# A change to a kernel

A Trainium2 kernel in raw Bass. Each change is traced through the code before it is run; then its result is given, and at the end why.

## The inputs

From the reference program:

~~~python
D_MODEL = 1024
BATCH = 1
SEQ = 256
DEPTH = 1
HEAD_DIM = 64
Q_BLOCK = 128
RMS_EPS = 1e-6
NEG_INF = -1e30
FORCE_SCORE = 1e9
N_BUCKETS = 32
BUCKET_EXACT = 16
BUCKET_MAX_DIST = 2048
A_HEADS = 4
A_CMP_LEN = 32
A_CMP_STRIDE = 16
A_PHI_HIDDEN = 128
A_SEL_BLOCK = 64
A_SEL_TOPK = 16
A_WINDOW = 512
B_GROUPS = ((128, 1), (512, 4), (2048, 16))
B_HEADS_PER_GROUP = 2
B_HEADS = B_HEADS_PER_GROUP * len(B_GROUPS)
C_HEADS = 4
D_HEADS = 4
D_Q_LORA = 256
D_KV_LORA = 128
D_NOPE = 64
D_ROPE = 32
D_VDIM = 64
ROPE_THETA = 10000.0
D_FF = 2816
FFN_CONV_WIDTH = 3
N_BRANCHES = 4
IN_SPLITS = (
    A_HEADS * HEAD_DIM,
    6 * HEAD_DIM,
    3 * A_HEADS,
    3 * B_HEADS * HEAD_DIM,
    3 * C_HEADS * HEAD_DIM,
    C_HEADS,
    D_Q_LORA,
    D_KV_LORA,
    D_ROPE,
)
D_IN = sum(IN_SPLITS)
A_OUT = A_HEADS * HEAD_DIM
B_OUT = B_HEADS_PER_GROUP * HEAD_DIM
C_OUT = C_HEADS * HEAD_DIM
D_OUT = D_HEADS * D_VDIM
DEPTH_2 = 2
CHUNK = 64
N_MEM = 256
EPS = 1e-6
IDX_HEADS = 8
def setup_inputs(seed=0):
    out = dict(first_inputs(seed))
    for name, value in second_inputs(seed + 1).items():
        if name != "x":
            out[name + "_2"] = value
    return out
def setup_inputs(seed=0):
    import zlib
    import numpy as np
    out = dict(_drawn_inputs(seed))
    spreads = {}
    factors = {'mla_q_norm': 3.219,
     'l0_ffn1_norm_2': 7.658,
     'l0_mix_norm_2': 3.895,
     'l0_a_q_norm_2': 8.0,
     'l0_a_k_norm_2': 8.0,
     'l0_idx_k_norm_2': 6.261,
     'l0_b_q_norm_2': 8.0,
     'l0_b_k_norm_2': 8.0,
     'l0_b_lq1_2': 8.0,
     'l0_b_lk1_2': 8.0,
     'l0_b_lq2_2': 21.416,
     'l0_b_subln_2': 8.0,
     'l0_mem_norm_2': 8.0,
     'l0_mem_src_norm_2': 8.0,
     'l0_mem_q_norm_2': 8.0,
     'l0_mem_k_norm_2': 8.0,
     'l0_ffn2_norm_2': 8.0,
     'l1_ffn1_norm_2': 8.0,
     'l1_mix_norm_2': 8.0,
     'l1_c_q_norm_2': 8.0,
     'l1_c_k_norm_2': 8.0,
     'l1_c_rel_bias_2': 4.272,
     'l1_mem_norm_2': 8.0,
     'l1_mem_src_norm_2': 8.0,
     'l1_mem_q_norm_2': 8.0,
     'l1_mem_k_norm_2': 8.0,
     'l1_ffn2_norm_2': 32.293,
     'l0_b_lk2_2': 8.0}
    for name, (base, spread) in spreads.items():
        noise = np.random.default_rng([zlib.crc32(name.encode()), seed]).standard_normal(out[name].shape)
        drawn = base * np.exp(spread * noise) if base else spread * noise
        out[name] = jnp.asarray(drawn.astype(out[name].dtype))
    for name, factor in factors.items():
        out[name] = (out[name] * factor).astype(out[name].dtype)
    return out
~~~

## The kernel

This version passes the check below. Parts that the changes do not touch are left out, as marked.

~~~python
import math
import numpy as np
import concourse.bass as bass
from concourse import mybir
F32 = mybir.dt.float32
F32R = mybir.dt.float32r
ACT = mybir.ActivationFunctionType
ALU = mybir.AluOpType
AX = mybir.AxisListType
P = 128
S = 256
NB = S // P
D = 1024
KT = D // P
DH = 64
FF = 2816
FT = FF // P
EPS = 1e-6
NEG = -1e30
TAKEN = -3e38
HALF = 512
# ... lines 22 to 24 left out
TOE = 384
# ... lines 26 to 37 left out
class Columns:
    def __init__(self, **widths):
        self.at, self.n = {}, 0
        for name, w in widths.items():
            self.at[name] = (self.n, w)
            self.n += w
# ... lines 44 to 48 left out
PARAM = Columns(mla_q=2, mla_kv=1, a_q=1, a_k=1, idx_k=1, b_q=1, b_k=1, subln=1, c_q=1, c_k=1,
                mq0=1, mk0=1, mq1=1, mk1=1, conv_w=3 * 2 * FT, conv_b=2 * FT, cmp_pos=32,
                gains=14 * KT, w2k=P, w2v=DH, lam=4 * DH, f_bias=4, rel=10, t5=12)
ROWS = ["attn_pre", "ffn_pre", "attn_post", "ffn_post", "l0_ffn1", "l0_mix", "l0_src", "l0_mem", "l0_ffn2",
# ... lines 53 to 84 left out
class Matrix:
    def __init__(self, first, count, width):
        self.first, self.count, self.width = first, count, width
        self.per = SLOT // width
        self.slots = -(-count // self.per)
    def slot(self, i):
        return self.first + i // self.per
# ... lines 92 to 95 left out
def by_chunk(w, width, chunks=None):
# ... lines 97 to 102 left out
def first_in_columns():
    h64 = lambda base, i: list(range(base + 64 * i, base + 64 * i + 64))
    a_q, kv, b, c = 0, 256, 652, 1804
# ... lines 106 to 115 left out
    rows = (h64(kv, 3) + h64(kv, 5) + list(range(640, 652)) + list(range(b + 768, b + 1152))
            + list(range(c + 512, c + 768)) + list(range(2572, 2576)) + list(range(2576, 2992)))
# ... lines 118 to 122 left out
def stream_plan():
    plan = [("in_t", 15 * KT, P), ("in_n", 3 * KT, HALF), ("mla", 3, HALF), ("phi", 32, P)]
    for i in range(4):
        plan += [(f"gate{i}", 2 * KT, HALF), (f"branch{i}", 2 if i == 1 else 4, HALF)]
    plan += [("w_o", 2 * KT, HALF), ("up", FT * 2 * KT, P), ("down", 2 * FT, HALF)]
# ... lines 128 to 137 stand in the diff
        out[name] = Matrix(first, count, width)
        first += out[name].slots
    return out, first
def pack_stream(x):
    plan, slots = stream_plan()
# ... lines 143 to 147 left out
    tiles, rows = first_in_columns()
# ... lines 149 to 160 left out
    for layer in range(2):
# ... lines 162 to 172 left out
            pieces["even_out"] = by_tile(g("w_out"), HALF)
        else:
            pieces["odd"] = by_chunk(g("w_in"), HALF)
            pieces["odd_out"] = by_tile(g("w_out"), HALF)
    for name, m in plan.items():
        assert len(pieces[name]) == m.count, name
        for i, piece in enumerate(pieces[name]):
# ... lines 180 to 192 left out
    for layer in range(2):
# ... lines 194 to 212 left out
def pack_band_bias(x):
    table = x["l1_c_rel_bias_2"]
    return np.ascontiguousarray(table[511 - np.arange(TOE)].T)
NAMES = ["squares_ready", "sums_ready", "means_ready", "roots_ready", "rows_scaled", "tiles_turned",
         "turned_by_act", "turned_by_dve", "highs_ready", "banks_filled", "drained_by_act", "drained_by_dve",
# ... lines 218 to 224 stand in the diff
    def __call__(self, instruction):
        self.n += 1
        instruction.then_inc(self.sem, 1)
        self.engine.wait_ge(self.sem, self.n)
class Core:
    def __init__(self, nc, stream):
        self.nc = nc
        self.plan, self.slots = stream_plan()
# ... lines 233 to 243 left out
        self.xh = t("xh", [P, KT, S], F32R)
        self.xl = t("xl", [P, KT, S], F32R)
# ... lines 246 to 252 left out
        turned = self.top
# ... lines 254 to 267 left out
        self.gain = t("gain", [P, 2, D])
        self.inv = t("inv", [P, 8])
# ... lines 270 to 272 left out
        self.param = t("param", [P, PARAM.n])
# ... lines 274 to 278 left out
        self.ident = CONST(self.const, "ident")
        self.products = self.u[:, 1, 2600:3368].rearrange("p (b g h d) -> p b g h d", b=NB, g=3, h=2)
        self.bank = [nc.alloc_psum_tensor(f"bank{i}", [P, HALF], F32) for i in range(8)]
        sem = nc.alloc_semaphore
# ... lines 283 to 289 stand in the diff
    def tile(self, name, shape, dtype=F32):
        size = int(np.prod(shape[1:])) * 4
        out = self.nc.alloc_sbuf_tensor_at(name, shape, dtype, offset=self.top)
# ... lines 293 to 297 left out
    def split_high(self, act, last):
        for n in range(self.act_next, min(last + LEAD, self.slots - 1) + 1):
            act.wait_ge(self.slot_loaded[n % RING], 16 * (n // RING + 1))
            act.activation(self.high[:, n % RING, :], self.raw[:, n % RING, :], ACT.Copy).then_inc(self.high_split, 1)
            self.act_next = n + 1
    def split_low(self, dve, last):
        for n in range(self.dve_next, min(last + LEAD, self.slots - 1) + 1):
            dve.wait_ge(self.high_split, n + 1)
            if n in self.unsplit:
                dve.drain().then_inc(self.low_split, 1)
                self.dve_next = n + 1
                continue
            dve.tensor_tensor(self.low[:, n % RING, :], self.raw[:, n % RING, :],
                              self.high[:, n % RING, :].bitcast(F32), ALU.subtract).then_inc(self.low_split, 1)
            self.dve_next = n + 1
    def piece(self, pe, m, i, width=None):
        if i % m.per == 0:
            pe.wait_ge(self.low_split, m.slot(i) + 1)
        at, r = m.offset(i), m.slot(i) % RING
        cut = slice(at, at + (width or m.width))
        return self.high[:, r, cut], self.low[:, r, cut]
    def release(self, instruction, m, i):
        if m.ends_slot(i):
            instruction.then_inc(self.slot_used, 1)
    def finish_output(self, instruction, m, i, s):
        instruction.then_inc(self.slot_used if m.ends_slot(i) else s["banks_filled"], 1)
    def wait_output(self, engine, m, i, s, others):
        if m.ends_slot(i):
            engine.wait_ge(self.slot_used, m.slot(i) + 1)
        else:
            engine.wait_ge(s["banks_filled"], others)
def mm3(pe, out, left, right, start, stop):
    (lh, ll), (rh, rl) = left, right
    pe.matmul(out, lh, rh, start=start, stop=False)
    pe.matmul(out, lh, rl, start=False, stop=False)
    return pe.matmul(out, ll, rh, start=False, stop=stop)
def mm(pe, out, left, right, start, stop):
    return pe.matmul(out, left, right, start=start, stop=stop)
# ... lines 336 to 338 left out
class Stage:
    def __init__(self, core):
        self.core = core
    def tensor(self, pe, s):
        pass
    def scalar(self, act, s):
        pass
    def vector(self, dve, s):
        pass
    def gpsimd(self, pool, s):
        pass
class Setup(Stage):
    def __init__(self, core, dram):
        super().__init__(core)
        self.dram = dram
        self.table = core.u[:, 0, 0:TABLE.n]
    def loads(self):
        c, dram = self.core, self.dram
        return [(c.const[:, :], dram["const"]), (c.param[:, :], dram["param"]), (self.table, dram["table"]),
                (c.h[:, :, :], dram["x"].rearrange("(b p) d -> p b d", p=P))]
    def tensor(self, pe, s):
        c = self.core
        pe.wait_ge(c.first_loaded, 16 * len(self.loads()))
        mm(pe, c.bank[0][0:10, 0:TOE], PARAM(c.param, "rel")[0:32], TABLE(self.table, "hot_rel")[0:32],
           True, True).then_inc(s["out_ready"], 1)
        mm(pe, c.bank[1][0:12, 0:TOE], PARAM(c.param, "t5")[0:32], TABLE(self.table, "hot_t5")[0:32],
           True, True).then_inc(s["out_ready"], 1)
    def scalar(self, act, s):
        self.core.split_high(act, 0)
    def vector(self, dve, s):
        c = self.core
        c.split_low(dve, 0)
        dve.wait_ge(s["out_ready"], 2)
        dve.tensor_tensor(c.small_rows[0:10, 0, :], c.bank[0][0:10, 0:TOE], TABLE(self.table, "rel_mask")[0:10],
                          ALU.add).then_inc(s["out_taken"], 1)
        dve.tensor_copy(c.small_rows[0:12, 1, :], c.bank[1][0:12, 0:TOE]).then_inc(s["out_taken"], 1)
class Loads:
    def __init__(self, *pairs):
        self.pairs = pairs
    def start(self, core, pool):
        for dst, src in self.pairs:
            pool.dma_start(dst, src).then_inc(core.loaded, 16)
            core.loads += 1
    def finish(self, core, pool):
        pool.wait_ge(core.loaded, 16 * core.loads)
# ... lines 384 to 388 left out
class Turn(Stage):
    def __init__(self, core, batches, base=0):
        super().__init__(core)
        self.base, self.batches = base, []
# ... lines 393 to 410 left out
        return sum(engine in b for b in self.by[:g + 1])
# ... lines 412 to 414 left out
        for g, need, sources, width, kind, dst, gain in self.batches[n][1]:
# ... lines 416 to 425 left out
    def square_rows(self, act, s, n):
        c = self.core
        segments, _, cols = self.batches[n]
        for i, src, factor, at in segments:
# ... lines 430 to 433 left out
            act.activation(sq, src, ACT.Square).then_inc(s["squares_ready"], 1)
# ... lines 435 to 438 left out
        for g, need, sources, width, kind, dst, gain in self.batches[n][1]:
# ... lines 440 to 452 left out
        for i, src, factor, at in segments:
# ... lines 454 to 459 left out
        for i, src, factor, at in segments:
# ... lines 461 to 467 left out
        for i, src, factor, at in segments:
# ... lines 469 to 475 left out
        for g, need, sources, width, kind, dst, gain in self.batches[n][1]:
# ... lines 477 to 492 left out
    def tensor(self, pe, s):
        for n in range(len(self.batches)):
            self.turn_rows(pe, s, n)
    def scalar(self, act, s):
        for n in range(len(self.batches)):
            self.square_rows(act, s, n)
            self.copy_high(act, s, n)
    def vector(self, dve, s):
        step = Steps(dve, s["dve_step"])
        for n in range(len(self.batches)):
            self.scale_rows(dve, s, n, step)
            self.copy_low(dve, s, n)
class Source:
    def __init__(self, core, rows, dst, tiles=KT, gain=None, norm=False, base=2):
        self.core, self.rows, self.dst, self.tiles, self.norm = core, rows, dst, tiles, norm
        self.banks = {0: (0, 1, 2, 3), 4: (4, 5, 6, 7), 2: (4, 5, 6, 7, 2, 3)}[base]
        n = ROWS.index(gain) * KT if gain else None
        self.gain = PARAM(core.param, "gains")[:, n:n + KT] if gain else None
    def bank(self, k):
        return self.core.bank[self.banks[k % len(self.banks)]][:, 0:S]
    def tensor(self, pe, s, first=0, end=KT):
        for k in range(first, min(end, self.tiles)):
            if k >= len(self.banks):
                pe.wait_ge(s["low_turned"], k - len(self.banks) + 1)
            for b in range(NB):
                last = pe.transpose(self.bank(k)[:, b * P:(b + 1) * P], self.rows[:, b, k * P:(k + 1) * P],
                                    self.core.ident)
            last.then_inc(s["rows_turned"], 1)
# ... lines 521 to 557 left out
        dve.tensor_scalar(c.inv[:, 0:2], c.inv[:, 0:2], 1.0 / D, EPS, ALU.mult, ALU.add).then_inc(s["norm_means"], 1)
# ... lines 559 to 561 left out
        dve.tensor_scalar(c.inv[:, 4:6], c.inv[:, 2:4], factor, None, ALU.mult).then_inc(s["scaled_ready"], 1)
# ... lines 563 to 568 left out
        dve.tensor_copy(c.inv_row[:, :], c.bank[7][:, 0:S]).then_inc(s["row_ready"], 1)
        dve.wait_ge(s["row_ready"], 1)
class ProjectTurned(Stage):
    def __init__(self, core, name, tiles, source, dram, loads):
        super().__init__(core)
        self.dram = dram
        self.m, self.tiles, self.source, self.loads = core.plan[name], tiles, source, loads
        self.last = [(t + 1) * KT - 1 for t in range(tiles)]
        self.others = [sum(not self.m.ends_slot(i) for i in self.last[:t + 1]) for t in range(tiles)]
    def gpsimd(self, pool, s):
        c = self.core
        for rows, n, heads in (("rel_rows", 0, 10), ("t5_rows", 1, 12)):
            pool.dma_start(self.dram[rows], c.small_rows[0:heads, n, :]).then_inc(c.bounced, 16)
        pool.wait_ge(c.bounced, 32)
        self.loads.start(c, pool)
        self.loads.finish(c, pool)
# ... lines 585 to 599 left out
    def scalar(self, act, s):
        self.source.scalar(act, s)
        self.core.split_high(act, self.m.slot(self.last[-1]))
    def vector(self, dve, s):
        c = self.core
        self.source.vector(dve, s, row=True)
        for t in range(self.tiles):
            c.split_low(dve, self.m.slot(self.last[t]))
            if t == 0:
                self.source.take_row(dve, s)
            c.wait_output(dve, self.m, self.last[t], s, self.others[t])
            dve.tensor_tensor(c.t[:, t, :], c.bank[t % 4][:, 0:S], c.inv_row[:, :], ALU.mult)\
               .then_inc(s["drained_by_dve"], 1)
class Project(Stage):
    def __init__(self, core, x, jobs, loads=None, source=None, scale=False, batches=None,
                 masked=0):
        super().__init__(core)
        self.masked = masked
        self.source, self.scale = source, scale
        self.x, self.jobs, self.loads = x, jobs, loads
        self.turn = Turn(core, batches or [None] * len(jobs), base=4)
        ends = [j[0].ends_slot(j[1] + len(j[2]) - 1) for j in jobs]
        self.others = [sum(not e for e in ends[:n + 1]) for n in range(len(jobs))]
    def gpsimd(self, pool, s):
        if self.masked:
            pool.memset(self.core.bias[0:DH, 0:self.masked, S - DH:S], NEG)
        if self.loads:
            self.loads.start(self.core, pool)
            self.loads.finish(self.core, pool)
# ... lines 629 to 633 left out
        xh, xl = self.x
        if self.source:
            self.source.tensor(pe, s)
        for n, (m, i0, kts, width, dst) in enumerate(self.jobs):
# ... lines 638 to 662 left out
        for n, (m, i0, kts, width, dst) in enumerate(self.jobs):
# ... lines 664 to 675 left out
        step = Steps(dve, s["dve_step"])
        if self.source:
            self.source.vector(dve, s)
        for n, (m, i0, kts, width, dst) in enumerate(self.jobs):
# ... lines 680 to 694 left out
    def __init__(self, core, name, x, kts, factor=1.0, gain=None, loads=None, source=None):
        super().__init__(core)
        self.source = source
        self.m, self.x, self.kts, self.factor, self.gain, self.loads = core.plan[name], x, kts, factor, gain, loads
    def gpsimd(self, pool, s):
        if self.loads:
            self.loads.start(self.core, pool)
            self.loads.finish(self.core, pool)
    def tensor(self, pe, s):
        c, m = self.core, self.m
        xh, xl = self.x
# ... lines 706 to 742 left out
        step = Steps(dve, s["sum_step"])
# ... lines 744 to 762 left out
class Ffn(Residual):
    def __init__(self, core, up, down, source, factor=1.0, gain=None, conv=False, loads=None):
        super().__init__(core, down, (core.hh, core.hl), FT, factor, gain, loads)
        self.up, self.conv, self.rows = core.plan[up], conv, source
        work = core.square[:, :, :].rearrange("p a b -> p (a b)")
        part = lambda at, n, w: work[:, at:at + n * w].rearrange("p (n w) -> p n w", n=n)
        self.product = part(0, 2, S)
        self.silu = part(2 * S, 3, S)
        self.mixed = part(2 * S, 3, HALF)
        self.scaled_in = part(2 * S + 3 * HALF, 2, HALF)
# ... lines 773 to 793 left out
    def scalar(self, act, s):
# ... lines 795 to 800 left out
        for step in range(FT + 1 + late):
# ... lines 802 to 818 left out
            if 0 <= step - late - 1 < FT:
                f = step - late - 1
                act.wait_ge(s["gates_ready"], f + 1)
                act.activation(c.hh[:, f, :], self.product[:, f % 2, :], ACT.Copy).then_inc(s["highs_ready"], 1)
        Residual.scalar(self, act, s)
    def vector(self, dve, s):
        c = self.core
        self.rows.vector(dve, s, self.factor, row=True)
# ... lines 827 to 830 left out
        for step in range(FT + 2 + late):
            if step < FT:
                f = step
                dve.wait_ge(c.slot_used, self.up.first + f + 1)
# ... lines 835 to 845 left out
                else:
                    if f >= 3:
                        dve.wait_ge(s["gates_ready"], f - 2)
                    dve.tensor_tensor(self.silu[:, f % 3, :], ps[:, 0:S], row, ALU.mult).then_inc(s["convolved"], 1)
            if self.conv and 0 <= step - 1 < FT:
                f = step - 1
                dve.wait_ge(s["scores_ready"], f + 1)
                for j in (1, 0):
                    back = 2 - j
                    for part, col in ((0, f), (1, FT + f)):
                        if j == 0:
                            dve.wait_ge(s["dve_step"], 2 * f + 1 + part)
# ... lines 858 to 864 left out
            if 0 <= step - late - 1 < FT:
# ... lines 866 to 871 left out
                dve.tensor_tensor(self.product[:, f % 2, :], gate, value, ALU.mult).then_inc(s["gates_ready"], 1)
# ... lines 873 to 880 left out
class Merge(Stage):
    TILES = ((0, 1), (2,), (3, 4), (5, 6))
    def __init__(self, core):
        super().__init__(core)
        self.source = Source(core, core.o, (core.oh, core.ol), 7, base=4)
# ... lines 886 to 916 left out
    def scalar(self, act, s):
        c = self.core
        for n in range(4):
            gate = c.plan[f"gate{n}"]
            for half in range(2):
# ... lines 922 to 928 left out
                act.wait_ge(c.slot_used, gate.first + 2 * half + 2)
                for b in range(NB):
# ... lines 931 to 933 left out
                    act.activation(c.square[:, q // 2, (q % 2) * HALF:(q % 2 + 1) * HALF], c.bank[q][:, :],
                                   ACT.Sigmoid, scale=c.inv[:, 2 + b:3 + b]).then_inc(s["gates_ready"], 1)
    def vector(self, dve, s):
        c = self.core
        step = Steps(dve, s["dve_step"])
        for n in range(4):
            gate = c.plan[f"gate{n}"]
            for half in range(2):
# ... lines 942 to 946 left out
                if half == 0:
                    c.split_low(dve, gate.first + gate.slots)
                    dve.wait_ge(c.slot_used, gate.first + gate.slots + 1)
                for b in range(NB):
# ... lines 951 to 954 left out
                    if n == 0:
                        dve.tensor_tensor(out, g, c.bank[4 + q][:, :], ALU.mult).then_inc(s["out_taken"], 1)
                    else:
# ... lines 958 to 972 stand in the diff
            self.loads.start(self.core, pool)
            self.loads.finish(self.core, pool)
# ... lines 975 to 977 left out
        bank = self.core.bank[self.SCORE_BANKS[i % 3]]
        return bank[:, :].rearrange("p (n k) -> p n k", n=2)[:, 0:u.n, 0:u.nk]
    def tensor(self, pe, s):
        c, units = self.core, self.units
        def score(i):
            u = units[i]
            if i >= 3:
                pe.wait_ge(s["logits_ready" if units[i - 3].bias is not None else "probs_ready"], i - 2)
# ... lines 986 to 989 left out
        def turn(i):
# ... lines 991 to 1014 left out
        for i in range(len(units) + 1):
            if i < len(units):
                turn(i)
            if i + 3 < len(units):
# ... lines 1019 to 1024 stand in the diff
        def exp(i):
            u = units[i]
            act.wait_ge(s["logits_ready"], i + 1)
            if i >= 4:
                act.wait_ge(s["probs_turned"], i - 3)
            for j in range(u.n):
                dst = c.prob[:, i % 4, j, 0:u.nk]
                src, scale = (dst, 1.0) if u.bias is not None else (self.scores(i)[:, j, :], u.scale)
                col = u.cols.start + j * (u.cols.step or 1)
                last = act.activation(dst, src, ACT.Exp, bias=c.nmax[:, col:col + 1],
                                      scale=scale, accum_out=c.den[:, col:col + 1])
            last.then_inc(s["probs_ready"], 1)
        exp(0)
        for i, u in enumerate(units):
# ... lines 1039 to 1041 left out
            if i >= 2:
                act.wait_ge(s["out_ready"], i - 1)
            size, tiles = u.parts[0], u.n * len(u.parts)
# ... lines 1045 to 1050 stand in the diff
        def logits(i):
            u = units[i]
            dve.wait_ge(s["scores_ready"], i + 1)
# ... lines 1054 to 1075 left out
        for i in range(len(units) + 2):
            if i + 2 < len(units):
                logits(i + 2)
            if self.select and i < 8 and i % 2 == 0:
# ... lines 1080 to 1085 stand in the diff
        step(dve.reciprocal(r, core.den[:, u.cols]))
        if factor is not None:
            step(dve.tensor_tensor(r, r, factor, ALU.mult))
        if not add:
            return dve.tensor_tensor(dst, ps, r.unsqueeze(2).to_broadcast([P, u.n, u.dv]), ALU.mult)
        for j in range(u.n):
            col = u.cols.start + j * (u.cols.step or 1)
            last = dve.scalar_tensor_tensor(dst[:, j, :], ps[:, j, :], core.rden[:, col:col + 1], dst[:, j, :],
# ... lines 1094 to 1098 left out
class Compress(Stage):
    def __init__(self, core):
# ... lines 1101 to 1122 left out
    def tensor(self, pe, s):
# ... lines 1124 to 1130 left out
        mm(pe, c.bank[2][:, 4:8], upto, self.lf[:, 1, :], False, True).then_inc(s["scores_ready"], 1)
# ... lines 1132 to 1140 left out
        mm(pe, c.bank[6][0:16, 0:DH], self.g[:, 1, :], PARAM(c.param, "w2v"), True, True).then_inc(s["out_ready"], 1)
    def scalar(self, act, s):
        c = self.core
        step = Steps(act, s["act_step"])
        act.wait_ge(s["sums_ready"], 1)
        step(act.activation(self.t2, self.t1, ACT.Abs))
        step(act.activation(self.t2, self.t2, ACT.Exp, scale=-1.0))
# ... lines 1148 to 1152 left out
        act.wait_ge(c.slot_used, self.m.first + self.m.slots)
        act.activation(self.g, c.bank[0][:, 0:32].rearrange("p (a c) -> p a c", a=2), ACT.Gelu_apprx_tanh)\
           .then_inc(s["gates_ready"], 1)
    def vector(self, dve, s):
        c = self.core
        step = Steps(dve, s["dve_step"])
        step(dve.memset(c.xn[:, 1, :], 0.0))
        for rows, at in ((slice(0, DH), 0), (slice(DH, P), 16)):
            tok = c.t[rows, 4, :].rearrange("p (c l) -> p l c", l=16)
            pos = PARAM(c.param, "cmp_pos")[rows]
            for part in range(2):
                cut = slice(16 * part, 16 * part + 16)
                last = dve.tensor_tensor(self.x[rows, cut, at:at + 15], tok[:, :, part:part + 15],
# ... lines 1166 to 1168 left out
        for b in range(NB):
            last = dve.tensor_tensor(self.t1[:, b, :], c.u[:, b, 780:784], bias, ALU.add)
# ... lines 1171 to 1195 left out
class Rope(Turn):
    def __init__(self, core, groups, q, kv, rope, k):
        super().__init__(core, [((), groups)])
        self.q, self.kv, self.rope, self.k = q, kv, rope, k
    def vector(self, dve, s):
        c = self.core
        step = Steps(dve, s["dve_step"])
        for b in range(NB):
# ... lines 1204 to 1207 left out
            kv = self.kv(b).rearrange("p (h d) -> p h d", h=4)
# ... lines 1209 to 1222 left out
class Dilated(Stage):
    def __init__(self, core, kept_products, base):
# ... lines 1225 to 1234 left out
    def scalar(self, act, s):
        act.wait_ge(s["inputs_ready"], 1)
        for b in range(NB):
            last = act.activation(self.e[:, b], self.e[:, b], ACT.Exp)
        last.then_inc(s["probs_ready"], 1)
    def vector(self, dve, s):
        step = Steps(dve, s["dve_step"])
# ... lines 1242 to 1244 left out
        for g in range(3):
            last = dve.tensor_tensor(e[:, :, g], m, nm[:, :, g], ALU.subtract)
# ... lines 1247 to 1254 left out
        for g in range(3):
            last = dve.tensor_tensor(e[:, :, g], e[:, :, g], total, ALU.mult)
        step(last)
        for b in range(NB):
            x = self.products[:, b].rearrange("p g h d -> p (g h) d")
            w = e[:, b].rearrange("p g h -> p (g h)").unsqueeze(2).to_broadcast([P, 6, DH])
            last = dve.tensor_tensor(self.t[:, b].rearrange("p g h d -> p (g h) d"), x, w, ALU.mult)
# ... lines 1262 to 1266 left out
class Select(Stage):
    def __init__(self, core, q, k, weights):
        super().__init__(core)
        self.q, self.k, self.weights = q, k, weights
        c = core
        self.relu = c.square[:, 0, :].rearrange("p (n j k) -> p n j k", n=2, j=2)
        self.score = c.xn[:, 1, 0:HALF].rearrange("p (b k) -> p b k", b=NB)
        self.best = c.xn[:, 1, HALF:HALF + 16].rearrange("p (b k) -> p b k", b=NB)
        self.w = c.square[:, 2, 0:16].rearrange("p (b h) -> p b h", b=NB)
        self.units = [(b, pair) for b in range(NB) for pair in ((0, 2), (1, 3), (4, 6), (5, 7))]
    def tensor(self, pe, s):
        c = self.core
        for i, (b, pair) in enumerate(self.units):
            nk = (b + 1) * P
            if i >= 2:
                pe.wait_ge(s["probs_ready"], i - 1)
            for j, h in enumerate(pair):
                last = mm(pe, c.bank[i % 2][:, j * S:j * S + nk], self.q(h)[:, b * P:(b + 1) * P],
                          self.k(h)[:, 0:nk], True, True)
            last.then_inc(s["scores_ready"], 1)
    def scalar(self, act, s):
        c = self.core
        for i, (b, pair) in enumerate(self.units):
            nk = (b + 1) * P
            act.wait_ge(s["scores_ready"], i + 1)
            if i >= 2:
                act.wait_ge(s["out_taken"], i - 1)
# ... lines 1294 to 1299 stand in the diff
        for b in range(NB):
            step(dve.tensor_scalar(self.w[:, b, :], self.weights(b), 8 ** -0.5, None, ALU.mult))
        for i, (b, pair) in enumerate(self.units):
            nk = (b + 1) * P
            dve.wait_ge(s["probs_ready"], i + 1)
            for j, h in enumerate(pair):
# ... lines 1306 to 1308 left out
                else:
                    m = dve.scalar_tensor_tensor(score, r, w, score, ALU.mult, ALU.add)
                    if j == 0:
                        step(m)
            m.then_inc(s["out_taken"], 1)
# ... lines 1314 to 1319 stand in the diff
        nk = (b + 1) * P
        score = self.score[:, b, 0:nk]
        if quarter == 0:
            step(dve.memset(score[0:DH, nk - DH:nk], NEG))
        for n in range(TOP_K // 8 // 4):
            step(dve.max(self.best[:, b, :], score))
            step(dve.match_replace(score, self.best[:, b, :], score, TAKEN))
# ... lines 1327 to 1332 stand in the diff
        lam = PARAM(c.param, "lam").rearrange("p (n d) -> p n d", n=4)
        for n in range(2):
            step(dve.tensor_tensor(c.square[:, 0, n * DH:(n + 1) * DH], lam[:, 2 * n, :], lam[:, 2 * n + 1, :], ALU.mult))
        dve.tensor_reduce(c.small[:, 144:146], c.square[:, 0, 0:2 * DH].rearrange("p (n d) -> p n d", n=2),
                          AX.X, ALU.add).then_inc(s["sums_ready"], 1)
# ... lines 1338 to 1341 left out
    def scalar(self, act, s):
        c = self.core
        act.wait_ge(s["sums_ready"], 1)
        act.activation(c.small[:, 146:148], c.small[:, 144:146], ACT.Exp).then_inc(s["probs_ready"], 1)
LAMBDA_INIT = 0.8 - 0.6 * math.exp(0.0)
class Store(Stage):
    def __init__(self, core, out):
        super().__init__(core)
        self.out = out
    def gpsimd(self, pool, s):
        c = self.core
        pool.dma_start(self.out, c.h[:, :, :]).then_inc(c.stored, 16)
        pool.wait_ge(c.stored, 16)
def half(tile, h, cols=slice(None)):
    return tile[(h % 2) * DH:(h % 2 + 1) * DH, h // 2, cols]
def block_cut(b):
    return slice(b * P, (b + 1) * P)
def first_units(c, compress):
    units = []
    rel = c.bias
    pairs = ((0, 2), (1, 3))
    for b in range(NB):
        nk, parts = (b + 1) * P, [P] * (b + 1)
        keys, qs = slice(0, nk), block_cut(b)
        for pair in pairs:
# ... lines 1367 to 1382 left out
    for b in range(NB):
        nk, parts = (b + 1) * P, [P] * (b + 1)
        keys, qs = slice(0, nk), block_cut(b)
# ... lines 1386 to 1394 left out
    at = base + 12
    for b in range(NB):
        nk, parts = (b + 1) * P, [P] * (b + 1)
        keys, qs = slice(0, nk), block_cut(b)
        for pair in pairs:
# ... lines 1400 to 1406 left out
        for pair in ((0, 1), (2, 3)):
            heads = slice(pair[0], pair[0] + 2)
            v = [[c.u[:, t, 1584 + h * P + DH:1584 + (h + 1) * P] for t in range(b + 1)] for h in pair]
            dst = c.o[:, b, 640:896].rearrange("p (h d) -> p h d", d=DH)[:, heads, :]
            mask = CONST(c.const, "causal")[:, S - nk:S].unsqueeze(1).to_broadcast([P, 2, nk])
            units.append(Unit([c.t[0:96, 15 + h, qs] for h in pair], [c.t[0:96, 19 + h, keys] for h in pair], v, parts,
# ... lines 1413 to 1422 stand in the diff
    return segments, groups
def turn_groups(rows, tiles, dst, gain, need, t0, cut):
    return [(need, [rows[:, (q + j) * P:(q + j + 1) * P] for j in range(min(4, tiles - q))], P, "f32",
# ... lines 1426 to 1447 stand in the diff
    turned = (c.oh, c.ol)
    out.append(Residual(c, f"wo{layer}", turned, heads, source=Source(c, c.o, turned, heads, base=0)))
    return out
def out_turn(c, tiles, gain=None, segments=()):
# ... lines 1452 to 1462 left out
def first_mixer(c, dram):
    x, u = (c.xh, c.xl), c.u
    segments, groups = [], []
    for b in range(NB):
        q, kv = u[:, b, 784:1040], u[:, b, 1040:1168]
        segments += [(q.unsqueeze(1), 1.0), (kv.unsqueeze(1), 1.0)]
        for tile, rows, g in ((0, q[:, 0:P], "mla_q"), (1, q[:, P:2 * P], "mla_q"), (2, kv, "mla_kv")):
            col = PARAM(c.param, g)[:, tile % 2:tile % 2 + 1]
            cut = (slice(None), slice(tile, tile + 1), block_cut(b))
            groups.append((2 * b + (2 if tile == 2 else 1), [rows], P, "pair", (c.latent_h[cut], c.latent_l[cut]), col))
# ... lines 1473 to 1475 left out
    st = [ProjectTurned(c, "in_t", 15, Source(c, c.h, x, gain="attn_pre", norm=True), dram,
                        Loads(spread(dram["rel_rows"], dram["rel_wide"]))),
          Project(c, x, jobs,
                  Loads((c.bias[:, 0:10, :], toeplitz(dram["rel_wide"], 10)),
                        (c.gain[:, 0, :], dram_row(dram, "attn_post")), (c.gain[:, 1, :], dram_row(dram, "ffn_post"))),
                  scale=True, batches=[None, (segments, groups), None])]
    m = c.plan["mla"]
    turned = []
    for b in range(NB):
        for n, at in enumerate((1200, 2096)):
# ... lines 1486 to 1493 left out
    units, base = first_units(c, compress)
# ... lines 1495 to 1499 left out
def even_mixer(c, dram):
# ... lines 1501 to 1504 left out
    batches = [head_batch(c, 3584, P, 12, "idx_k"), head_batch(c, 0, HALF, 0, "a_q"), head_batch(c, HALF, HALF, 4, "a_k"),
               head_batch(c, 2 * HALF, HALF, 8, None), head_batch(c, 3 * HALF, HALF, 13, "b_q"),
               head_batch(c, 4 * HALF, HALF, 17, "b_k"), None, None]
    st = [Project(c, x, jobs, source=Source(c, c.h, x, gain="l0_mix", norm=True), scale=True, batches=batches,
# ... lines 1509 to 1515 stand in the diff
        keys, qs = slice(0, nk), block_cut(b)
        for pair in ((0, 1), (2, 3)):
            for part in range(2):
                at, heads = 2 * len(units), slice(pair[0], pair[0] + 2)
# ... lines 1520 to 1525 left out
    for b in range(NB):
        nk, parts = (b + 1) * P, [P] * (b + 1)
        keys, qs = slice(0, nk), block_cut(b)
        for pair in ((0, 2), (1, 3), (4, 6), (5, 7)):
            at, heads = 2 * len(units), slice(pair[0], pair[1] + 1, 2)
            dst = c.o[:, b, 0:HALF].rearrange("p (h d) -> p h d", d=DH)[:, heads, :]
            v = [[u[:, k, 2560 + h * DH:2560 + (h + 1) * DH] for k in range(b + 1)] for h in pair]
# ... lines 1533 to 1539 stand in the diff
def odd_mixer(c, dram):
    x, u, t, m = (c.xh, c.xl), c.u, c.t, c.plan["odd"]
    batches = [head_batch(c, n * HALF, HALF, 4 * n, "c_q" if n < 2 else "c_k") for n in range(4)] + [None, None]
    st = [Project(c, x, [(m, n * KT, range(KT), HALF, [u[:, b, n * HALF:(n + 1) * HALF] for b in range(NB)])
                         for n in range(6)], source=Source(c, c.h, x, gain="l1_mix", norm=True), scale=True,
                  batches=batches, masked=16)]
    units = []
    for b in range(NB):
        nk, parts = (b + 1) * P, [P] * (b + 1)
        keys, qs = slice(0, nk), block_cut(b)
        for q in range(4):
            for r in range(2):
                pair = (4 * q + r, 4 * q + r + 2)
                at, heads = 2 * len(units), slice(pair[0], pair[1] + 1, 2)
                dst = c.o[:, b, :].rearrange("p (h d) -> p h d", d=DH)[:, heads, :]
                v = [[u[:, k, 2 * D + h * DH:2 * D + (h + 1) * DH] for k in range(b + 1)] for h in pair]
                units.append(Unit([half(t, h, qs) for h in pair], [half(t[:, 8:16, :], h, keys) for h in pair], v,
                                  parts, DH ** -0.5, DH, scaled(c, dst), slice(at, at + 2), c.bias[:, heads, S - nk:S]))
    st.append(Attention(c, units, fill=16))
# ... lines 1559 to 1565 stand in the diff
    st += [Ffn(c, "up", "down", rows("ffn_pre"), gain=c.gain[:, 1, :], conv=True,
               loads=Loads((c.bias[:, 0:12, :], toeplitz(dram["t5_wide"], 12))))]
    for layer in range(2):
        l = f"l{layer}"
# ... lines 1570 to 1579 stand in the diff
        st.append(Ffn(c, f"up2_{layer}", f"down2_{layer}", rows(l + "_ffn2"), factor=0.5, loads=Loads(*after)))
    st.append(Store(c, out.rearrange("a (b p) d -> p (a b) d", p=P)))
    return st
def program(nc, dram, out):
    core = Core(nc, dram["stream"])
# ... lines 1585 to 1589 left out
        engine.nop(nofuse=True)
    with nc.Block() as block:
# ... lines 1592 to 1615 left out
        def _(sp):
            for dst, src in stages[0].loads():
                sp.dma_start(dst, src).then_inc(core.first_loaded, 16)
            for n in range(core.act_next):
                if n >= RING:
                    sp.wait_ge(core.slot_used, n - RING + 1)
                sp.dma_start(core.raw[:, n % RING, :], core.stream[n]).then_inc(core.slot_loaded[n % RING], 16)
def kernel(**inputs):
# ... lines 1624 to 1632 left out
    dram = {k: nc.dram_tensor(k + "_dram", v.shape, F32, kind="ExternalInput").ap() for k, v in arrays.items()}
    for name, heads in (("rel_rows", 10), ("t5_rows", 12)):
        dram[name] = nc.dram_tensor(name + "_dram", (heads, TOE), F32, kind="Internal").ap()
    for name, heads in (("rel_wide", 10), ("t5_wide", 12), ("band_wide", 16)):
        dram[name] = nc.dram_tensor(name + "_dram", (heads, P, TOE), F32, kind="Internal").ap()
# ... lines 1638 to 1641 left out
~~~

## The check

Each version is built for the chip and then run in the instruction-level simulator with its race detector on. The run must end, and the outputs must be finite and agree with the reference within bounds. A version can fail by a data race, a semaphore race, a deadlock, NaN or inf, wrong values, a read of memory that it has not written, or a refusal by the build. The simulator fills memory that was never written with NaN and refuses most reads of bytes that still belong to an earlier tile. The race detector takes semaphore waits and drains, with what follows from them, as order. Queue order serves between TensorE's matmuls and transposes, except in the row-tile case below; on another engine it does not order a compute instruction's write after an earlier compute instruction's read, whatever the distance. It also counts as data races, when nothing orders them, two engines on one PSUM bank and 32-partition quadrant, reads included; two matmuls from different row tiles of one tiling mode into one bank and quadrant; and two Pool instructions in which different Q7 cores both read or both write the same 16 partitions, the cores being counted from each operand's start partition. A wait on an engine's compute instruction covers its earlier compute instructions. Most reads of SBUF or PSUM bytes last written under another tensor's name are refused, padding included.

## Change 1, to the kernel above

~~~diff
--- before.py
+++ after.py
@@ -128,10 +128,11 @@
     for layer in range(2):
         plan += [(f"up1_{layer}", FT * 2 * KT, P), (f"down1_{layer}", 2 * FT, HALF)]
         if layer == 0:
-            plan += [("even_tail", KT, S), ("even", 7 * KT, HALF), ("even_out", 2 * KT, HALF)]
+            plan += [("even_tail", KT, S), ("even", 7 * KT, HALF), ("wkv0", 2 * KT, HALF), ("wkv1", 2 * KT, HALF),
+                     ("even_out", 2 * KT, HALF)]
         else:
             plan += [("odd", 6 * KT, HALF), ("odd_out", 2 * KT, HALF)]
-        plan += [(f"wq{layer}", KT, HALF), (f"wkv{layer}", 2 * KT, HALF), (f"wo{layer}", 8, HALF)]
+        plan += [(f"wq{layer}", KT, HALF), (f"wo{layer}", 8, HALF)]
         plan += [(f"up2_{layer}", FT * 2 * KT, P), (f"down2_{layer}", 2 * FT, HALF)]
     out, first = {}, 0
     for name, count, width in plan:
@@ -218,7 +219,8 @@
          "gates_ready", "hidden_ready", "convolved", "scores_ready", "logits_ready", "probs_ready",
          "probs_turned", "probs_copied", "out_ready", "out_taken", "inputs_ready", "partial_ready",
          "act_step", "dve_step", "sum_step", "rows_turned", "high_turned", "low_turned", "norm_squares",
-         "norm_means", "norm_roots", "inverse_ready", "wide_ready", "wide_turned", "row_ready", "scaled_ready"]
+         "norm_means", "norm_roots", "inverse_ready", "wide_ready", "wide_turned", "row_ready", "scaled_ready",
+         "mem_turned", "mem_high", "mem_low", "mem_filled", "mem_stored"]
 class Steps:
     def __init__(self, engine, sem):
         self.engine, self.sem, self.n = engine, sem, 0
@@ -283,7 +285,7 @@
         self.slot_loaded = [sem(f"slot_loaded{i}") for i in range(RING)]
         self.high_split, self.low_split, self.slot_used = sem("high_split"), sem("low_split"), sem("slot_used")
         self.stage_done, self.loaded, self.stored = sem("stage_done"), sem("loaded"), sem("stored")
-        self.bounced, self.first_loaded = sem("bounced"), sem("first_loaded")
+        self.bounced, self.first_loaded, self.mem_loaded = sem("bounced"), sem("first_loaded"), sem("mem_loaded")
         self.sets = [{n: sem(f"{n}_{'even' if i == 0 else 'odd'}") for n in NAMES} for i in range(2)]
         self.act_next = self.dve_next = 0
         self.loads = 0
@@ -958,15 +960,94 @@
                         dve.wait_ge(s["out_taken"], 4 * n + q)
                         step(dve.tensor_tensor(c.square[:, 2, 0:HALF], g, c.bank[4 + q][:, :], ALU.mult))
                         dve.tensor_tensor(out, out, c.square[:, 2, 0:HALF], ALU.add).then_inc(s["out_taken"], 1)
+class MemoryFill:
+    BANK = 7
+    TURN_WEIGHT = 2
+    def __init__(self, core, units):
+        self.core = core
+        self.steps = []
+        for layer in range(2):
+            for k in range(KT):
+                self.steps.append(("turn", layer, k, 0, 0))
+            for n in range(2):
+                for b in range(NB):
+                    for k in range(KT):
+                        self.steps.append(("mm", layer, k, n, b))
+        weights = np.cumsum([self.TURN_WEIGHT if step[0] == "turn" else 1 for step in self.steps])
+        self.cuts = [0] + [int(np.searchsorted(weights, weights[-1] * (i + 1) / units, side="right"))
+                           for i in range(units)]
+    def part(self, i):
+        return self.steps[self.cuts[i]:self.cuts[i + 1]]
+    def half_bank(self, k):
+        return self.core.bank[self.BANK][:, (k % 2) * S:(k % 2 + 1) * S]
+    def gain(self, layer, k):
+        n = ROWS.index(f"l{layer}_src") * KT + k
+        return PARAM(self.core.param, "gains")[:, n:n + 1]
+    def tensor(self, pe, s, i):
+        c = self.core
+        for kind, layer, k, n, b in self.part(i):
+            if kind == "turn":
+                if k >= 2:
+                    pe.wait_ge(s["mem_low"], KT * layer + k - 1)
+                elif layer and k == 0:
+                    pe.wait_ge(s["mem_stored"], 4 * layer)
+                for block in range(NB):
+                    last = pe.transpose(self.half_bank(k)[:, block_cut(block)], memory_rows(c)[:, block, k * P:(k + 1) * P],
+                                        c.ident)
+                last.then_inc(s["mem_turned"], 1)
+                continue
+            m, group = c.plan[f"wkv{layer}"], 4 * layer + 2 * n + b
+            if k == 0:
+                pe.wait_ge(s["mem_low"], KT * (layer + 1))
+                if group:
+                    pe.wait_ge(s["mem_stored"], group)
+            w = c.piece(pe, m, n * KT + k)
+            last = mm3(pe, c.bank[self.BANK][:, :], (c.xh[:, k, block_cut(b)], c.xl[:, k, block_cut(b)]), w,
+                       k == 0, k == KT - 1)
+            if b == NB - 1:
+                c.release(last, m, n * KT + k)
+            elif k == KT - 1:
+                last.then_inc(s["mem_filled"], 1)
+    def scalar(self, act, s, i):
+        c = self.core
+        for kind, layer, k, n, b in self.part(i):
+            if kind == "turn":
+                act.wait_ge(s["mem_turned"], KT * layer + k + 1)
+                act.activation(c.xh[:, k, :], self.half_bank(k), ACT.Copy, scale=self.gain(layer, k))\
+                   .then_inc(s["mem_high"], 1)
+                continue
+            m = c.plan[f"wkv{layer}"]
+            c.split_high(act, m.slot(n * KT + k))
+            if k < KT - 1:
+                continue
+            if b == NB - 1:
+                act.wait_ge(c.slot_used, m.slot(n * KT + k) + 1)
+            else:
+                act.wait_ge(s["mem_filled"], 2 * layer + n + 1)
+            act.activation(memory_kv(c, layer)[:, b, n * HALF:(n + 1) * HALF], c.bank[self.BANK][:, :], ACT.Copy,
+                           scale=c.inv[:, 6 + b:7 + b]).then_inc(s["mem_stored"], 1)
+    def vector(self, dve, s, i):
+        c = self.core
+        for kind, layer, k, n, b in self.part(i):
+            if kind == "turn":
+                dve.wait_ge(s["mem_high"], KT * layer + k + 1)
+                dve.scalar_tensor_tensor(c.xl[:, k, :], self.half_bank(k), self.gain(layer, k), c.xh[:, k, :].bitcast(F32),
+                                         ALU.mult, ALU.subtract).then_inc(s["mem_low"], 1)
+            else:
+                c.split_low(dve, c.plan[f"wkv{layer}"].slot(n * KT + k))
+def memory_rows(c):
+    return c.u[:, :, 0:D]
+def memory_kv(c, layer):
+    return c.gain if layer else c.u[:, :, D:2 * D]
 class Unit:
     def __init__(self, q, k, v, parts, scale, dv, finish, cols, bias=None, minus=False, extra=None):
         self.q, self.k, self.v, self.parts, self.scale, self.dv = q, k, v, parts, scale, dv
         self.finish, self.cols, self.bias, self.minus, self.extra = finish, cols, bias, minus, extra
         self.n, self.nk = len(q), sum(parts)
 class Attention(Stage):
-    def __init__(self, core, units, select=None, loads=None, fill=0):
+    def __init__(self, core, units, select=None, loads=None, fill=0, filler=None):
         super().__init__(core)
-        self.fill = fill
+        self.fill, self.filler = fill, filler
         self.units, self.select, self.loads = units, select, loads
     def gpsimd(self, pool, s):
         if self.loads:
@@ -1019,6 +1100,8 @@
                 score(i + 3)
             if i:
                 value(i - 1)
+            if self.filler and i < len(units):
+                self.filler.tensor(pe, s, i)
     def scalar(self, act, s):
         c, units = self.core, self.units
         c.split_high(act, -LEAD)
@@ -1045,6 +1128,8 @@
             act.activation(c.prob_t[0:size, i % 2, 0:tiles, :],
                            c.bank[2 + i % 2][0:size, 0:tiles * P].rearrange("p (n q) -> p n q", q=P),
                            ACT.Copy).then_inc(s["probs_copied"], 1)
+            if self.filler:
+                self.filler.scalar(act, s, i)
     def vector(self, dve, s):
         c, units = self.core, self.units
         step = Steps(dve, s["dve_step"])
@@ -1080,6 +1165,8 @@
                 self.select.search(dve, step, 4 + i // 2)
             if i >= 2:
                 finish(i - 2)
+            if self.filler and i < len(units):
+                self.filler.vector(dve, s, i)
 def scaled(core, dst, factor=None, add=False):
     def finish(dve, step, u, ps):
         r = core.rden[:, u.cols]
@@ -1294,6 +1381,12 @@
             ps = c.bank[i % 2][:, :].rearrange("p (j k) -> p j k", j=2)[:, :, 0:nk]
             act.activation(self.relu[:, i % 2, :, 0:nk], ps, ACT.Relu, scale=DH ** -0.5)\
                .then_inc(s["probs_ready"], 1)
+        act.wait_ge(c.mem_loaded, 16)
+        for b in range(NB):
+            act.activation(c.u[:, b, D:2 * D], memory_rows(c)[:, b, :], ACT.Square, accum_out=c.inv[:, 6 + b:7 + b])\
+               .then_inc(s["norm_squares"], 1)
+        act.wait_ge(s["norm_means"], 1)
+        act.activation(c.inv[:, 6:8], c.inv[:, 6:8], ACT.Sqrt).then_inc(s["norm_roots"], 1)
     def vector(self, dve, s):
         c = self.core
         step = Steps(dve, s["dve_step"])
@@ -1314,6 +1407,10 @@
             dve.wait_ge(s["out_taken"], i + 1)
             if b == 1:
                 self.search(dve, step, i % 4)
+        dve.wait_ge(s["norm_squares"], NB)
+        dve.tensor_scalar(c.inv[:, 6:8], c.inv[:, 6:8], 1.0 / D, EPS, ALU.mult, ALU.add).then_inc(s["norm_means"], 1)
+        dve.wait_ge(s["norm_roots"], 1)
+        dve.reciprocal(c.inv[:, 6:8], c.inv[:, 6:8])
     def search(self, dve, step, part):
         c = self.core
         b, quarter = part // 4, part % 4
@@ -1327,6 +1424,12 @@
         if quarter == 3:
             step(dve.tensor_scalar(c.taken[:, b, 0:nk], score, TAKEN, NEG, ALU.not_equal, ALU.mult))
 class Lambda(Stage):
+    def __init__(self, core, mem):
+        super().__init__(core)
+        self.mem = mem
+    def gpsimd(self, pool, s):
+        c = self.core
+        pool.dma_start(memory_rows(c), self.mem).then_inc(c.mem_loaded, 16)
     def vector(self, dve, s):
         c = self.core
         step = Steps(dve, s["dve_step"])
@@ -1413,10 +1516,10 @@
                               96 ** -0.5, DH, scaled(c, dst), slice(at, at + 2), mask))
             at += 2
     return units, base
-def head_batch(c, at, width, t0, gain, head=DH):
+def head_batch(c, at, width, t0, gain, head=DH, source=None):
     segments, groups = [], []
     for b in range(NB):
-        rows = c.u[:, b, at:at + width]
+        rows = (c.u if source is None else source)[:, b, at:at + width]
         if gain:
             segments.append((rows.rearrange("p (h d) -> p h d", d=head), 1.0))
         groups += turn_groups(rows, width // P, c.t, PARAM(c.param, gain) if gain else None, len(segments), t0, block_cut(b))
@@ -1426,22 +1529,19 @@
              dst[:, t0 + q:t0 + min(q + 4, tiles), cut], gain) for q in range(0, tiles, 4)]
 def memory_stages(c, layer):
     u, t, heads = c.u, c.t, 4
-    wkv, wq, wo = c.plan[f"wkv{layer}"], c.plan[f"wq{layer}"], c.plan[f"wo{layer}"]
-    mem = c.u[:, :, 2048:3072]
+    wq, kv = c.plan[f"wq{layer}"], memory_kv(c, layer)
     x = (c.xh, c.xl)
-    keys, queries = head_batch(c, 0, HALF, 0, f"mk{layer}", P), head_batch(c, D, HALF, 4, f"mq{layer}", P)
+    keys = head_batch(c, 0, HALF, 0, f"mk{layer}", P, kv)
+    queries = head_batch(c, 2 * D, HALF, 4, f"mq{layer}", P)
     both = (keys[0] + queries[0], keys[1] + [(g[0] + NB, *g[1:]) for g in queries[1]])
-    out = [Project(c, x, [(wq, 0, range(KT), HALF, [u[:, b, D:D + HALF] for b in range(NB)])],
-                   source=Source(c, c.h, x, gain=f"l{layer}_mem", norm=True), scale=True),
-           Project(c, x, [(wkv, n * KT, range(KT), HALF, [u[:, b, n * HALF:(n + 1) * HALF] for b in range(NB)])
-                          for n in range(2)], source=Source(c, mem, x, gain=f"l{layer}_src", norm=True), scale=True,
-                   batches=[both, None])]
+    out = [Project(c, x, [(wq, 0, range(KT), HALF, [u[:, b, 2 * D:2 * D + HALF] for b in range(NB)])],
+                   source=Source(c, c.h, x, gain=f"l{layer}_mem", norm=True), scale=True, batches=[both])]
     units = []
     for b in range(NB):
         for pair in ((0, 1), (2, 3)):
             at = 2 * len(units)
             dst = c.o[:, b, 0:HALF].rearrange("p (h d) -> p h d", h=heads)[:, pair[0]:pair[0] + 2, :]
-            v = [[u[:, k, HALF + h * P:HALF + (h + 1) * P] for k in range(NB)] for h in pair]
+            v = [[kv[:, k, HALF + h * P:HALF + (h + 1) * P] for k in range(NB)] for h in pair]
             units.append(Unit([t[:, 4 + h, block_cut(b)] for h in pair], [t[:, h, :] for h in pair], v, [P, P],
                               P ** -0.5, P, scaled(c, dst), slice(at, at + 2)))
     out.append(Attention(c, units))
@@ -1509,7 +1609,7 @@
                   masked=12)]
     select = (Select(c, lambda h: half(t[:, 8:12, :], h), lambda h: t[(h % 2) * DH:(h % 2 + 1) * DH, 12, :],
                      lambda b: u[:, b, 3712:3720]))
-    st += [Lambda(c), select]
+    st += [Lambda(c, dram["mem"].rearrange("(b p) d -> p b d", p=P)), select]
     units = []
     for b in range(NB):
         nk, parts = (b + 1) * P, [P] * (b + 1)
@@ -1533,7 +1633,7 @@
             units.append(Unit([half(t, h, qs) for h in pair], [half(t[:, 4:8, :], h, keys) for h in pair], v, parts,
                               DH ** -0.5, DH, scaled(c, dst), slice(at, at + 2), c.bias[:, heads, S - nk:S],
                               extra=c.taken[:, b, 0:nk].unsqueeze(1).to_broadcast([P, 2, nk])))
-    st.append(Attention(c, units, select))
+    st.append(Attention(c, units, select, filler=MemoryFill(c, len(units))))
     norms = [(c.o[:, b, HALF:D].rearrange("p (h d) -> p h d", d=P), 1.0 - LAMBDA_INIT) for b in range(NB)]
     st.append(out_turn(c, 8, PARAM(c.param, "subln"), norms))
     return st
@@ -1559,7 +1659,6 @@
     return st
 def stages_of(c, dram, out):
     x, turned = (c.xh, c.xl), (c.oh, c.ol)
-    mem = dram["mem"].rearrange("(b p) d -> p b d", p=P)
     rows = lambda gain: Source(c, c.h, x, gain=gain, norm=True)
     st = [Setup(c, dram)]
     st += first_mixer(c, dram)
@@ -1570,10 +1669,10 @@
         st.append(Ffn(c, f"up1_{layer}", f"down1_{layer}", rows(l + "_ffn1"), factor=0.5))
         if layer == 0:
             st += even_mixer(c, dram)
-            st.append(Residual(c, "even_out", turned, KT, loads=Loads((c.u[:, :, 2048:3072], mem))))
+            st.append(Residual(c, "even_out", turned, KT))
         else:
             st += odd_mixer(c, dram)
-            st.append(Residual(c, "odd_out", turned, KT, loads=Loads((c.u[:, :, 2048:3072], mem)),
+            st.append(Residual(c, "odd_out", turned, KT,
                                source=Source(c, c.o, turned, base=0)))
         st += memory_stages(c, layer)
         after = [(c.bias[:, 0:16, :], toeplitz(dram["band_wide"], 16))] if layer == 0 else []
~~~

### Trace

1. Hunks in order.
- `stream_plan`: `wkv0`, `wkv1` move between `even` and `even_out`.
- `NAMES`: five `mem_*` semaphores per set, plus `mem_loaded`.
- `MemoryFill`: transposes and `mm3` into `bank[7]`; writes `xh`, `xl`, `u[:, :, D:2D]`, `c.gain`; reads `u[:, :, 0:D]`, `inv[:, 6:8]`.
- `Attention`: filler calls on PE, ACT and DVE after each unit.
- `Select`: squares of the memory rows into `u[:, b, D:2D]`, norm in `inv[:, 6:8]`.
- `Lambda`: DMA of `mem` into `u[:, :, 0:D]`.
- `head_batch`: `source` argument.
- `memory_stages`: one `Project`; queries at `2 * D`; keys and values from `memory_kv`.
- `even_mixer`, `stages_of`: filler passed in; two `mem` loads removed.

2. Semaphores. The printed `NAMES` lines give 12 + 26 = 38 names, now 43. Two sets make 86, up by 10, plus `mem_loaded`. With the core semaphores and `RING` slots the total stays below the 256 on the core, of which some are reserved. No SBUF tile is added.

3. Step list. Per layer there are 8 turns and 2·2·8 = 32 `mm` steps, so 80 steps, weight 2·(16 + 32) = 96. The even mixer has 8 units from the first loop (2 blocks × 2 pairs × 2 parts) and 8 from the second, 16 in all. Each unit gets weight 6. Cumulative weights run 2, 4, 6, ..., so `searchsorted(..., 6, side="right")` is 3 and `cuts` begins 0, 3, 6, 10. Unit 0 carries turns k = 0, 1, 2 of layer 0; unit 1 carries k = 3, 4, 5; unit 2 carries k = 6, 7 and two `mm` steps. The last cut is 80, so every step is issued.

4. The turns on PE. `half_bank(k)` is `bank[7][:, (k % 2) * S:(k % 2 + 1) * S]`. `bank[7]` is `[P, HALF]` in fp32, 512 × 4 = 2048 bytes, a single bank. Both halves lie in that bank on all 128 partitions, so in all four quadrants.
- k = 0, layer 0: neither branch waits. Two transposes write columns 0:256; `mem_turned` becomes 1.
- k = 1, layer 0: `k >= 2` is false, and `layer and k == 0` is false. No wait. Two transposes write columns 256:512; `mem_turned` becomes 2.
- k = 2: `pe.wait_ge(s["mem_low"], KT * layer + k - 1)` waits for 1, the DVE read of k = 0.
- k = 7: waits for `mem_low` ≥ 6, the DVE read of k = 5.

5. The readers. ACT for k = 0 runs `act.wait_ge(s["mem_turned"], KT * layer + k + 1)`, value 1, then reads `self.half_bank(0)`. DVE for k = 0 waits `mem_high` ≥ 1 and reads the same half. ACT before DVE on one k is ordered by `mem_high`.

Is ACT's read of half 0 ordered against PE's write of half 1 at k = 1? ACT waits only for count 1, which the k = 0 transpose raises. Its previous instruction is the `prob_t` copy of unit 0, whose waits concern PE work issued ahead of the filler (`turn(0)`, `out_ready`). PE's k = 1 transposes wait on nothing that ACT raises at or after this read. Neither direction has an edge. The Trainium skill ("PSUM — Partial Sum Buffer") states that a different address in the same bank and quadrant still collides, and that guarding goes by bank and quadrant, not by address. The check counts two engines on one bank and quadrant as a data race. The pair is unordered.

The pattern repeats. PE's k = 2 write waits only for DVE's k = 0 read, while ACT's and DVE's k = 1 reads of the other half are free to overlap it. ACT's k = 1 read (after `mem_turned` ≥ 2) and DVE's k = 0 read (after `mem_high` ≥ 1) are also unordered with each other, and reads count. The passing `Source` avoids this by giving each k a different bank through `self.banks[k % len(self.banks)]`.

6. Earlier new code: `Lambda` and `Select`. The DMA overwrites `u[:, :, 0:D]` after the `even` `Project` stage. The later readers printed for this mixer use `u` at 2560 and up and at 3712:3720, which lie outside 0:2048. The values of the first unit loop are left out. Stage ordering through `stage_done` is left out too. ACT waits `c.mem_loaded` ≥ 16 before the squares. `norm_squares` counts to `NB` = 2, DVE's `tensor_scalar` raises `norm_means`, ACT's `Sqrt` raises `norm_roots`, and DVE's `reciprocal` waits for it. Each wait value has exactly one increment that meets it. `inv` is `[P, 8]`, so 6:8 is in range. The final `reciprocal` has no increment, but its order to ACT's read in the next stage follows from printed waits: that read comes after PE's `mm3`, which waits `mem_low` ≥ 8, raised by later DVE compute instructions. No printed line here shows a fault ahead of step 5.

7. The `mm` groups. Group 0 waits `mem_low` ≥ 8, after every layer 0 turn read. Group g > 0 waits `mem_stored` ≥ g, so ACT's drain of the previous group is complete before `start=True` rewrites the bank. Layer 1, k = 0 waits `mem_stored` ≥ 4, which follows the last `mm3` reading `xh` and `xl`, so ACT's overwrite of `xh[:, 0, :]` is ordered through `mem_turned` ≥ 9. ACT's wait for b = 0 is `mem_filled` ≥ 2·layer + n + 1: 1, 2, 3, 4, matching one increment per (layer, n). For b = 1, piece n·8 + 7 must end a slot for `slot_used` to mark it; `Merge` waits on `gate.first + 2 * half + 2` for 16 pieces of width `HALF`, which gives 4 pieces a slot, so pieces 7 and 15 end slots. These waits close.

8. Stream ring. Each n holds two slots across both b passes, and `release` fires only on b = 1. `split_high` runs ahead to `last + LEAD`. `RING` and `LEAD` are left out, so a stall there cannot be counted. It could arise only at `mm` steps, from unit 2 on, after the unit 0 turns. The banks that `Attention` itself uses for scores and outputs are partly left out, so a second user of `bank[7]` is not settled.

9. Later stages. Layer 0 keys sit in `u[:, :, D:D + HALF]`, read by `head_batch(..., kv)` at offset 0 of `kv`; queries go to 2048:2560, clear of them. `both` shifts the query groups by `NB`, as before. Layer 1 keys and values go to `c.gain`, shape `[P, 2, D]`, whose last printed use is the first `Ffn`; they are written and read under the name `gain`. The removed `Project` and the removed loads take only their own waits with them. All of this comes after step 5.

10. Weighing. The bank conflict of step 5 follows from printed lines alone and has no ordering edge on any schedule. It appears in unit 0 of the even mixer's `Attention`, between ACT's read of `half_bank(0)` and PE's transposes into `half_bank(1)`. A ring stall or a clash with another user of `bank[7]` is only possible and comes no earlier. The run is expected to stop with a data race on PSUM bank 7.

Verdict before the run: it fails with a data race (chance of passing: 4 in 100).

### Result

The version failed with a data race.

~~~text
PsumBankConflict: PSUM bank conflict (core 0): Activation READ(bank7) and the earlier PE WRITE(bank7) both use PSUM bank 7, partitions 0-31, and nothing orders them: the earlier instruction is PE instruction #4579 and engine Activation is only synchronized with PE instructions through #4577.
Prior Instruction I-5204 :  PE Matmult out=[dt.float32@bank7_set+384:[[512, 128], [1, 128]]] in=[dt.float32@const_75_set:[[736, 128], [1, 128]], dt.float32@u_55_set+3848:[[7440, 128], [1, 128]]] start_tensor_calc=True stop_tensor_calc=True is_transpose=True tile_size=(128, 128) tile_position=(0, 0)  update:S[mem_turned_odd]++1
Current Instruction I-12311 : ACT Activation wait:S[mem_turned_odd]>=1 out=[dt.float32r@xh_53_set:[[2048, 128], [1, 256]]] in=[dt.float32@bank7_set:[[512, 128], [1, 256]], 0, dt.float32@param_76_set+271:[[809, 128], [1, 1]], 0] func=ActivationFunctionType.Copy  update:S[mem_high_odd]++1
~~~

## Trying a fix

Step 5 found this. I-5204, PE #4579, is turn k = 1's second transpose, at column 384; I-12311 reads half 0 for k = 0 and is ordered only through #4577. Each turn must wait for the previous turn's DVE read, which also orders that read before ACT's next.

~~~diff
--- before.py
+++ after.py
@@ -988,6 +988,6 @@
         for kind, layer, k, n, b in self.part(i):
             if kind == "turn":
-                if k >= 2:
-                    pe.wait_ge(s["mem_low"], KT * layer + k - 1)
+                if k:
+                    pe.wait_ge(s["mem_low"], KT * layer + k)
                 elif layer and k == 0:
                     pe.wait_ge(s["mem_stored"], 4 * layer)
~~~

For k = 1 to 7, PE waits for the DVE read of k - 1, itself after ACT's read, so bank 7 has one user at a time. ACT and DVE need nothing behind that wait in PE's printed order, so no cycle is seen. Likely risks are hidden ones: a ring stall from slots held across both b passes, since RING and LEAD are left out, and Project's handling of its last batch. Passing is somewhat likelier than not. Chance of passing: 64 in 100.

The patched version passed the check.

The run confirms that the wait orders bank 7 for the simulator; the patched version was not run on a chip. It cures the fault, giving up the overlap between one half's reads and the next half's transposes. The word "must" in the try is too strong: a second bank in `half_bank` would also serve if one is free; bank use is partly left out.

## Why change 1 failed

The deciding rule comes from the message and from the Trainium skill ("PSUM — Partial Sum Buffer"): two engines on one bank and quadrant need ordering, even on disjoint columns. In the passing kernel `Source` cycled over four or six banks and waited on `low_turned` before reusing one. By that page a chip would raise `PSUM_COLLISION` and likely give wrong reads when the accesses overlap (not run).

The trace in hindsight. Step 5 decided it. Two phrases of it are wrong, without effect on the cause. `Source` does not give each k a different bank; it reuses banks behind a wait. Unit 0's `prob_t` copy does not wait on `out_ready`, since the printed wait stands under `if i >= 2:`. The further pairs of step 5, ACT against DVE and PE's k = 2 write against the k = 1 reads, are ordered in the patched version by the same wait. Steps 6 and 8 rested on left-out lines, as did step 10 where it says that a clash with another user of `bank[7]` comes no earlier. Step 7 inferred four pieces a slot from `Merge`. The patched version leaves the `mm` groups, `Select` and `Lambda` unchanged, so in the simulator the ring stall, a second user of `bank[7]` and the unsignalled `reciprocal` raised nothing; on a chip these are not run.

To carry over. When two buffers lie in one PSUM bank and share a 32-partition quadrant, check that each access of PE, ACT or DVE to either buffer is ordered, by waits or drains and what follows from them, against every other engine's access to both, reads included. Where accesses to different buffers are to overlap, the buffers need different banks or different quadrants.
